# A change to a kernel

A Trainium2 kernel in Tile. Each change is traced through the code before it is run; then its result is given, and at the end why.

## The inputs

From the reference program:

~~~python
D_MODEL = 1024
BATCH = 1
SEQ = 512
DEPTH = 2
DEC_BATCH = 8
DEC_SEQ = 4
PAST_LEN = 1024
PAGE_SIZE = 128
N_A_LAYERS = DEPTH // 2
N_B_LAYERS = DEPTH - N_A_LAYERS
SSM_INNER = 2 * D_MODEL
SSM_HEAD_DIM = 64
SSM_HEADS = SSM_INNER // SSM_HEAD_DIM
SSM_GROUPS = 4
SSM_HEADS_PER_GROUP = SSM_HEADS // SSM_GROUPS
SSM_STATE = 128
CONV_WIDTH = 4
CONV_DIM = SSM_INNER + 2 * SSM_GROUPS * SSM_STATE
SSM_CHUNK = 128
SSM_IN_DIM = SSM_INNER + CONV_DIM + SSM_HEADS
ATT_HEAD_DIM = 128
KV_HEADS = D_MODEL // ATT_HEAD_DIM
WINDOWS = (128, 512, 2048)
DILATIONS = (1, 4, 16)
N_DIL_GROUPS = len(WINDOWS)
Q_HEADS = N_DIL_GROUPS * KV_HEADS
Q_WIDTH = Q_HEADS * ATT_HEAD_DIM
ATT_WIDTH = KV_HEADS * ATT_HEAD_DIM
B_IN_DIM = Q_WIDTH + ATT_WIDTH
WINDOW_MAX = max(WINDOWS)
N_BUCKETS = 32
MAX_DISTANCE = WINDOW_MAX
NORM_EPS = 1e-5
NEG_INF = -1e30
kernel_name = "yoco_ssd_dilated_window_step"
_drawn_inputs = setup_inputs
def setup_inputs(seed: int = 0) -> dict:
    key = jax.random.key(seed)
    ks = jax.random.split(key, 24)
    nrm = jax.random.normal
    f32 = jnp.float32
    n_old = min(WINDOW_MAX, PAST_LEN)
    dt0 = jnp.exp(jax.random.uniform(ks[0], (N_A_LAYERS, SSM_HEADS), f32)
                  * (math.log(0.1) - math.log(0.001)) + math.log(0.001))
    return {
        "x_prompt": nrm(ks[1], (BATCH, SEQ, D_MODEL), f32),
        "x_sample": nrm(ks[2], (DEC_BATCH, DEC_SEQ, D_MODEL), f32),
        "state_ssm": 0.5 * nrm(ks[3], (N_A_LAYERS, DEC_BATCH, SSM_HEADS, SSM_HEAD_DIM, SSM_STATE), f32),
        "state_conv": nrm(ks[4], (N_A_LAYERS, DEC_BATCH, CONV_WIDTH - 1, CONV_DIM), f32),
        "cache_kv": nrm(ks[5], (DEC_BATCH, n_old, 2, KV_HEADS, ATT_HEAD_DIM), f32),
        "a_norm": 1.0 + 0.02 * nrm(ks[6], (N_A_LAYERS, D_MODEL), f32),
        "a_w_in": nrm(ks[7], (N_A_LAYERS, D_MODEL, SSM_IN_DIM), f32) * D_MODEL ** -0.5,
        "a_conv_w": nrm(ks[8], (N_A_LAYERS, CONV_WIDTH, CONV_DIM), f32) * CONV_WIDTH ** -0.5,
        "a_conv_b": 0.02 * nrm(ks[9], (N_A_LAYERS, CONV_DIM), f32),
        "a_dt_bias": dt0 + jnp.log(-jnp.expm1(-dt0)),
        "a_A_log": jnp.log(jax.random.uniform(ks[10], (N_A_LAYERS, SSM_HEADS), f32, 1.0, 16.0)),
        "a_D": 1.0 + 0.02 * nrm(ks[11], (N_A_LAYERS, SSM_HEADS), f32),
        "a_gate_norm": 1.0 + 0.02 * nrm(ks[12], (N_A_LAYERS, SSM_INNER), f32),
        "a_w_out": nrm(ks[13], (N_A_LAYERS, SSM_INNER, D_MODEL), f32) * SSM_INNER ** -0.5,
        "rel_bias": 0.5 * nrm(ks[14], (N_BUCKETS, Q_HEADS), f32),
        "kv_norm": 1.0 + 0.02 * nrm(ks[15], (D_MODEL,), f32),
        "w_kv": nrm(ks[16], (D_MODEL, 2 * ATT_WIDTH), f32) * D_MODEL ** -0.5,
        "b_norm": 1.0 + 0.02 * nrm(ks[17], (N_B_LAYERS, D_MODEL), f32),
        "b_w_in": nrm(ks[18], (N_B_LAYERS, D_MODEL, B_IN_DIM), f32) * D_MODEL ** -0.5,
        "b_w_out": nrm(ks[19], (N_B_LAYERS, ATT_WIDTH, D_MODEL), f32) * ATT_WIDTH ** -0.5,
        "final_norm": 1.0 + 0.02 * nrm(ks[20], (D_MODEL,), f32),
    }
def setup_inputs(seed=0):
    import zlib
    import numpy as np
    out = dict(_drawn_inputs(seed))
    spreads = {}
    factors = {'a_D': 5.432, 'a_gate_norm': 4.046, 'kv_norm': 2.857, 'b_norm': 8.0, 'final_norm': 2.95}
    for name, (base, spread) in spreads.items():
        noise = np.random.default_rng([zlib.crc32(name.encode()), seed]).standard_normal(out[name].shape)
        drawn = base * np.exp(spread * noise) if base else spread * noise
        out[name] = __import__('jax').numpy.asarray(drawn.astype(out[name].dtype))
    for name, factor in factors.items():
        out[name] = (out[name] * factor).astype(out[name].dtype)
    return out
~~~

## The kernel

This version passes the check below. Parts that the changes do not touch are left out, as marked.

~~~python
import math
from contextlib import ExitStack
import numpy as np
import concourse.bacc as bacc
import concourse.bass as bass
import concourse.tile as tile
from concourse import mybir
from concourse._compat import with_exitstack
from concourse.masks import make_identity
F32 = mybir.dt.float32
F32R = mybir.dt.float32r
AF = mybir.ActivationFunctionType
ALU = mybir.AluOpType
AX = mybir.AxisListType
D = 1024
SEQ = 512
NB = 8
TS = 4
T = SEQ + NB * TS
HA = 256
HB = T - HA
KD = D // 128
NH = 32
HP = 64
NG = 4
NST = 128
INNER = 2048
CONV = 3072
NCT = CONV // 128
ATH = 8
PAST = 1024
NU = 640
SK = NU + TS
V0N = 32 * 63
V1N = 160
VN = V0N + 2 * V1N
EPS = 1e-5
NEG = -1e30
SLAB = 13
Z_AT = {1: range(2, 4), 2: range(4, 6), 3: range(6, 16)}
IN_ORDER = []
for _g in range(4):
    IN_ORDER += [("x", 16 + _g), ("x", 20 + _g)] + [("x", 4 * _g + _i) for _i in range(4)]
    if _g == 0:
        IN_ORDER[3:3] = [("z", 0), ("z", 1)]
    IN_ORDER += [("z", _i) for _i in Z_AT.get(_g, ())]
OCN = 1
POOL_A = (0, 1, 2, 3)
POOL_B = (0, 1, 2)
PRO, OFF, PACE = 9, 8, (57, 62, 64, 44)
LA, FA, FB = 2, 14, 15
def _bucket(dist):
    n = np.maximum(dist, 0)
    nf = np.maximum(n, 1).astype(np.float32)
    large = 16 + (np.log(nf / np.float32(16.0)) / np.float32(math.log(2048 / 16)) * np.float32(16.0)).astype(np.int32)
    return np.where(n < 16, n, np.minimum(large, 31))
def _one_hot(dist, valid):
    oh = np.zeros((33, dist.size), np.float32)
    d = np.where(valid, dist, 0).reshape(-1)
    v = valid.reshape(-1)
    col = np.arange(d.size)
    oh[_bucket(d)[v], col[v]] = 1.0
    oh[32, col[~v]] = 1.0
    return oh
def _union():
    low = np.arange(512)
    return np.concatenate([low[low % 16 < TS], np.arange(512, PAST)])
def _bias_one_hots():
# ... lines 69 to 81 left out
    for dil, nw in ((1, 128), (4, 128), (16, 128)):
        for t in range(TS):
            dd = PAST + t - pos
            smp.append(_one_hot(dd, (dd >= 0) & (dd % dil == 0) & (dd // dil <= nw)))
    return np.concatenate(parts, 1), np.stack(smp, 1)
def _consts():
# ... lines 88 to 112 left out
):
    nc = tc.nc
    dma = nc.sync.dma_start
    pinned = [False]
    def pin(ins):
        if pinned[0]:
            tc.keep_in_program_order(ins)
    hold = tc.keep_in_program_order
    def mm(*a, **k):
        pin(nc.tensor.matmul(*a, **k))
    def transpose(*a):
        pin(nc.tensor.transpose(*a))
    const = ctx.enter_context(tc.tile_pool(name="const", bufs=1))
    slab = ctx.enter_context(tc.tile_pool(name="slab", bufs=SLAB))
    wpool = ctx.enter_context(tc.tile_pool(name="wpool", bufs=2))
    psum = ctx.enter_context(tc.tile_pool(name="psum", bufs=1, space=bass.MemoryType.PSUM))
    dram = ctx.enter_context(tc.tile_pool(name="dram", bufs=1, space=bass.MemoryType.DRAM))
    def half(name, dt=F32, shape=(128, 4, T)):
        return slab.tile(list(shape), dt, name=name, tag="s")
    def pj(name, cols=512):
        return psum.tile([128, cols], F32, name=name, tag="pj", bufs=3)
    def pss(name, shape=(128, 512)):
        return psum.tile(list(shape), F32, name=name, tag="ss", bufs=5)
    def f32(ap):
        return ap.bitcast(F32)
    x_t = [half("x0"), half("x1")]
    gn = const.tile([128, 56], F32, name="gn")
# ... lines 140 to 142 left out
    ident = const.tile([128, 128], F32, name="ident")
    make_identity(nc, ident)
    ones = const.tile([128, 128], F32, name="ones")
    nc.vector.memset(ones, 1.0)
    inv = const.tile([128, 2], F32, name="inv")
    nc.vector.memset(inv[:, 0:1], 1.0 / D)
    nc.vector.memset(inv[:, 1:2], 0.25 / INNER)
    inv_d, inv_i = inv[:, 0:1], inv[:, 1:2]
    epst = const.tile([128, 1], F32, name="epst")
    nc.vector.memset(epst, EPS)
    warm = const.tile([128, 1], F32, name="warm")
    nc.scalar.activation(warm, epst, AF.Sqrt)
    csts = const.tile([128, 166], F32, name="csts")
    nc.gpsimd.dma_start(csts, cst)
    tri, smask, sel, hls = csts[:, 0:128], csts[:, 128:144], csts[:, 144:160], csts[:, 160:166]
    def fetch_w(src):
        raw = wpool.tile([128, 8, 128], F32, name="wraw", bufs=3)
        dma(raw, src)
        return raw
    def split_w(raw, both=None, lo_eng=nc.vector, fixed=False):
        if both is None:
            hi = wpool.tile([128, 8, 128], F32R, name="whi", bufs=2)
            lo = wpool.tile([128, 8, 128], F32R, name="wlo", bufs=2)
        else:
            hi, lo = both[:, 0], both[:, 1]
        a = nc.scalar.activation(hi, raw, AF.Copy)
        b = lo_eng.tensor_tensor(lo, raw, f32(hi), op=ALU.subtract)
        if fixed:
            hold(a)
            hold(b)
        return hi, lo
    def load_w(src, both=None, lo_eng=nc.vector):
        raw = fetch_w(src)
        with tc.high_priority():
            return split_w(raw, both, lo_eng)
    def hi_lo_rows(out, src, c, rows=128):
        nc.scalar.activation(out, src, AF.Copy, scale=hls[0:rows, c + 1:c + 2])
        nc.vector.scalar_tensor_tensor(out, src, hls[0:rows, c:c + 1], f32(out), op0=ALU.mult, op1=ALU.add)
    def thrice(dst, src):
        nc.gpsimd.tensor_copy(dst[:, :, 0:3 * TS].rearrange("p b (r c) -> p b r c", r=3),
                              src.rearrange("p (b c) -> p b c", c=TS)[:, :, None, :].to_broadcast([128, src.shape[1] // TS, 3, TS]))
    def proj_steps(p, ws, act_h, act_l, c0, c1, k0=0, k1=None):
        n = len(ws) * 8
        o = p[:, 0:c1 - c0]
        for k in range(k0, n if k1 is None else k1):
            hi, lo = ws[k // 8]
            ah, al = act_h[k // 4][:, k % 4, c0:c1], act_l[k // 4][:, k % 4, c0:c1]
            mm(o, hi[:, k % 8, :], ah, start=k == 0, stop=False)
            yield
            mm(o, hi[:, k % 8, :], al, start=False, stop=False)
            yield
            mm(o, lo[:, k % 8, :], ah, start=False, stop=k == n - 1)
            yield
    def full(*a, **k):
        for _ in proj_steps(*a, **k):
            pass
    BLK = (0, 128, 256, 384, T - 128)
    def ms_add(ms, sq, inv, first, last):
        for b, c0 in enumerate(BLK):
            mm(ms[:, b:b + 1], sq[:, c0:c0 + 128], inv, start=first and b == 0, stop=last, skip_group_check=True)
    def rstd_of(ms):
        sd = const.tile([128, 5], F32, name="sd", bufs=2)
# ... lines 205 to 215 left out
        rs = const.tile([128, T], F32, name="rstd", tag="rstd", bufs=2)
# ... lines 217 to 219 left out
    def rstd_fin(ms, n, b0s, dg, scale=1.0, later=False, keep=lambda ins: ins):
        nb = len(b0s)
        sd = const.tile([128, 5], F32, name="sd", bufs=2)
# ... lines 223 to 228 left out
        def spread():
            rp = pss("rp")
            mm(rp[:, 0:n], ones, dg[:, 0:n], start=True, stop=True)
            return rp
        return spread if later else spread()
    h1d = dram.tile([128, KD, T], F32, name="h1d")
    bvd = dram.tile([8, 32, VN], F32, name="bvd")
    bsd = dram.tile([8, 3, TS, SK], F32, name="bsd")
    acd = dram.tile([128, 128], F32, name="acd")
    ecd = dram.tile([128, 128], F32, name="ecd")
    asd = dram.tile([NH, 32], F32, name="asd")
    esd = dram.tile([NH, 32], F32, name="esd")
    eld = dram.tile([12, NH], F32, name="eld")
    vnd = dram.tile([NB, TS, ATH, 128], F32, name="vnd")
    def dap(t, off, ap):
        a = t[:]
        return bass.AP(tensor=a.tensor, offset=a.offset + off, ap=ap)
    actx = ExitStack()
    wk = actx.enter_context(tc.tile_pool(name="wk_a", bufs=2))
    ac = actx.enter_context(tc.tile_pool(name="ac", bufs=1))
    def tt(name, cols=T):
        return wk.tile([128, cols], F32, name=name, tag="t", bufs=4)
# ... lines 251 to 258 left out
    wd = wk.tile([128, 8, 32], F32, name="wd", bufs=1)
    dma(wd, w_dt)
    dcs = ac.tile([128, 2], F32, name="dcs")
# ... lines 262 to 265 left out
    cvp = ac.tile([128, NCT, 5], F32, name="cvp")
    dma(cvp, convp)
    scv = ac.tile([128, NCT, NB, 3], F32, name="scv")
    dma(scv, sconv)
    dsk = ac.tile([128, 16], F32, name="dsk")
    dma(dsk, dskip)
    cvo = ac.tile([128, NCT, 27], F32, name="cvo")
    sqx = [half("sqx0"), half("sqx1")]
    def x_square(i, c0, c1):
        hold(nc.scalar.activation(sqx[i][:, :, c0:c1], x_t[i][:, :, c0:c1], AF.Square))
    def x_sum(i, c0, c1):
        sq = sqx[i][:, :, c0:c1]
        hold(nc.vector.tensor_tensor(sq[:, 0:2], sq[:, 0:2], sq[:, 2:4], op=ALU.add))
        hold(nc.vector.tensor_tensor(sq[:, 0], sq[:, 0], sq[:, 1], op=ALU.add))
    def x_means(ms, i, c0, c1, one=False):
        n = c1 - c0
        b0s = [min(128 * b, n - 128) for b in range((n + 127) // 128)]
        for b, b0 in enumerate(b0s):
            mm(ms[:, b:b + 1], sqx[i][:, 0, c0 + b0:c0 + b0 + 128], inv_d, start=i + b == 0, stop=one or i == 1,
               skip_group_check=True)
        return ms, n, b0s
    def evac(o, p, rs):
        if rs is None:
            nc.scalar.copy(o, p)
        else:
            hold(nc.vector.tensor_tensor(o, p, rs, op=ALU.mult))
    def by_row(t, c0):
        return t[:, c0:c0 + NB * TS].rearrange("p (b c) -> p b c", c=TS)
    def conv_in(ti, pa, rs=None):
        cb = tt("cb", 3 + SEQ + NB * 7)
        cs = cb[:, 3 + SEQ:].rearrange("p (b c) -> p b c", c=7)
        nc.gpsimd.memset(cb[:, 0:3], 0.0)
        nc.gpsimd.tensor_copy(cs[:, :, 0:3], scv[:, ti])
        evac(cb[:, 3:3 + HA], pa[:, 0:HA], None if rs is None else rs[:, 0:HA])
        return cb, cs
    def conv_in2(cbs, pb, rs=None):
        cb, cs = cbs
        evac(cb[:, 3 + HA:3 + SEQ], pb[:, 0:SEQ - HA], None if rs is None else rs[:, HA:SEQ])
        evac(cs[:, :, 3:7], by_row(pb, SEQ - HA), None if rs is None else by_row(rs, SEQ))
    first = [16, 20, 0]
    def part(t, k, c0, c1):
        return t[k // 4][:, k % 4, c0:c1]
    def raw_high(k0, k1, c0, c1):
        for k in range(k0, k1):
            hold(nc.scalar.activation(part(x_h, k, c0, c1), part(x_t, k, c0, c1), AF.Copy, scale=g_a[:, k:k + 1]))
    def raw_low(k0, k1, c0, c1):
        for k in range(k0, k1):
            hold(nc.vector.scalar_tensor_tensor(part(x_l, k, c0, c1), part(x_t, k, c0, c1), g_a[:, k:k + 1],
                                                f32(part(x_h, k, c0, c1)), op0=ALU.mult, op1=ALU.subtract))
    def x_mul(k0, k1, c0, c1):
        for k in range(k0, k1):
            xk = part(x_t, k, c0, c1)
            hold(nc.vector.scalar_tensor_tensor(xk, xk, g_a[:, k:k + 1], rs_x[:, c0:c1], op0=ALU.mult, op1=ALU.mult))
    def x_high(c0, c1):
        for k in range(KD):
            hold(nc.scalar.activation(part(x_h, k, c0, c1), part(x_t, k, c0, c1), AF.Copy))
    def x_low(c0, c1, pool):
        for k in range(KD):
            hold((nc.gpsimd if k in pool else nc.vector).tensor_tensor(
                part(x_l, k, c0, c1), part(x_t, k, c0, c1), f32(part(x_h, k, c0, c1)), op=ALU.subtract))
    def passes(p, w, c0, c1, one=True, two=True, low_last=False):
        hi, lo = w
        o = p[:, 0:c1 - c0]
        second, third = ((lo, x_h), (hi, x_l)) if low_last else ((hi, x_l), (lo, x_h))
        for k in range(KD if one else 0):
            mm(o, hi[:, k, :], part(x_h, k, c0, c1), start=k == 0, stop=False)
            mm(o, second[0][:, k, :], part(second[1], k, c0, c1), start=False, stop=False)
        for k in range(KD if two else 0):
            mm(o, third[0][:, k, :], part(third[1], k, c0, c1), start=False, stop=k == KD - 1)
    def sums_of(c0, c1):
        ms = pss("ms")
        for i in range(2):
            sums = x_means(ms, i, c0, c1)
        return sums
    dga, dgb = tt("dgx"), tt("dgx")
    rs_x = const.tile([128, T], F32, name="rstd", tag="rstd", bufs=2)
# ... lines 342 to 392 left out
    tok = ac.tile([128, 6, 3, NH], F32, name="tok")
    dec = ac.tile([128, 12, NH], F32, name="dec")
    nega = ac.tile([128, 1], F32, name="nega")
    dp = [None]
    def dt_proj():
        dp[0] = pss("dp")
        for k in range(KD):
            for j in range(4):
                xk = x_t[k // 4][:, k % 4, :]
                o = dp[0][32 * j:32 * j + 32]
                mm(o[:, 0:128], wd[:, k, :], xk[:, 128 * j:128 * j + 128], start=k == 0, stop=False, skip_group_check=True)
                mm(o[:, 128:136], wd[:, k, :], xk[:, SEQ + 8 * j:SEQ + 8 * j + 8], start=False, stop=k == KD - 1,
                   skip_group_check=True)
    def dt_chain():
# ... lines 407 to 437 left out
        dma(dec, dap(eld, 0, [[0, 128], [1, 12 * NH]]))
        nc.gpsimd.memset(pads, 0.0)
        for i, s in enumerate((t2, t0, t4)):
            for r in range(2):
# ... lines 442 to 456 left out
    def conv(ti, pa, pb, out):
        cbs = conv_in(ti, pa)
        conv_in2(cbs, pb)
        conv_out(ti, cbs, out)
    def conv_out(ti, cbs, out):
        cb, cs = cbs
        nc.gpsimd.tensor_copy(cvo[:, ti, 0:3], cb[:, SEQ:SEQ + 3])
        nc.gpsimd.tensor_copy(cvo[:, ti, 3:27].rearrange("p (b c) -> p b c", c=3), cs[:, :, 4:7])
        n = SEQ + NB * 7
        o = tt("co", n)
# ... lines 467 to 474 left out
    def samp(a):
        v = a[:, SEQ + 3:SEQ + 4]
        return bass.AP(tensor=v.tensor, offset=v.offset, ap=[v.ap[0], [7, NB], [1, TS]])
    def bc(ap, n):
        return ap[:, :, None].to_broadcast([ap.shape[0], ap.shape[1], n])
    BT, CT = half("BT"), half("CT")
# ... lines 481 to 483 left out
    ssq = ac.tile([128, T], F32, name="ssq")
    def conv_dst(ti):
        if ti >= 16:
            return (BT if ti < 20 else CT)[:, ti % 4, :]
        if ti % 4 == 0:
            xs_t[ti // 4] = half("xs")
        return xs_t[ti // 4][:, ti % 4, :]
    def conv_tile(ti, w):
        pa, pb = pj("pa"), pj("pb")
        yield from proj_steps(pa, [w], x_h, x_l, 0, HA)
        yield from proj_steps(pb, [w], x_h, x_l, HA, T)
        conv(ti, pa[:, 0:HA], pb[:, 0:HB], conv_dst(ti))
    def z_part(g, i, th, p, c0, c1):
        p = p[:, 0:c1 - c0]
        nc.scalar.activation(th[:, c0:c1], p, AF.Tanh, scale=0.5)
        nc.vector.scalar_tensor_tensor(uz_t[g][:, i, c0:c1], th[:, c0:c1], 1.0, p, op0=ALU.add, op1=ALU.mult)
    def z_tile(zi, w):
        g, i = zi // 4, zi % 4
        if i == 0:
            uz_t[g] = half("uz")
        th = tt("zth")
        for c0, c1 in ((0, HA), (HA, T)):
            p = pj("pa" if c0 == 0 else "pb")
            yield from proj_steps(p, [w], x_h, x_l, c0, c1)
            z_part(g, i, th, p, c0, c1)
        z_done[g] = i + 1
        if g in v_done:
            gate_mul_a(g, i)
    def gate_skip(g):
        v, xs = v_t[g], xs_t[g]
        for i in range(4):
            vi = v[:, i, :]
            nc.vector.scalar_tensor_tensor(vi, xs[:, i, :], dsk[:, 4 * g + i:4 * g + i + 1], vi, op0=ALU.mult, op1=ALU.add)
        v_done.add(g)
        for i in range(z_done.get(g, 0)):
            gate_mul_a(g, i)
    def gate_mul_a(g, i):
        vi, uz = v_t[g][:, i, :], uz_t[g][:, i, :]
        last = g == 3
        (nc.vector if last else nc.gpsimd).tensor_tensor(vi, vi, uz, op=ALU.mult)
        if g == 0 and i == 0:
            nc.scalar.activation(ssq, vi, AF.Square)
            return
        sq = tt("sq")
        nc.scalar.activation(sq, vi, AF.Square)
        if last and i == 3:
            sq_last.append(sq)
        else:
            nc.gpsimd.tensor_tensor(ssq, ssq, sq, op=ALU.add)
    sq_last = []
    grp = {}
    def ssm_chunk(g, c):
        if c == 0:
            v_t[g] = half("v")
            grp[g] = {"st": None}
        xs, v, G = xs_t[g], v_t[g], grp[g]
        hs = slice(8 * g, 8 * g + 8)
        cc = slice(c * 128, (c + 1) * 128)
        m_t = wk.tile([128, 8, 128], F32, name="m", bufs=2)
        dma(m_t, dap(acd, (32 * c + 8 * g) * 128, [[0, 128], [128, 8], [1, 128]]))
        for h in range(8):
            nc.scalar.activation(m_t[:, h, :], m_t[:, h, :], AF.Relu, scale=-1.0,
                                 bias=tok[:, c, 0, 8 * g + h:8 * g + h + 1])
        nc.scalar.activation(m_t, m_t, AF.Exp, scale=-1.0)
        cbp = pss("cbp")
        transpose(cbp[:, 128:256], BT[:, g, cc], ident)
        mm(cbp[:, 0:128], BT[:, g, cc], CT[:, g, cc], start=True, stop=True)
        xp = pss("xp", (128, 4, 128))
        for i in range(4):
            transpose(xp[:, i, :], xs[:, i, cc], ident)
        bt = wk.tile([128, 128], F32, name="btok")
        nc.scalar.copy(bt, cbp[:, 128:256])
        xph = xp.rearrange("p a (h d) -> p (a h) d", d=HP)
        xdt = wk.tile([128, 8, HP], F32, name="xdt", tag="xd", bufs=3)
        nc.vector.tensor_tensor(xdt, xph, bc(tok[:, c, 1, hs], HP), op=ALU.mult)
        xdd = wk.tile([128, 8, HP], F32, name="xdd", tag="xd", bufs=3)
        nc.vector.tensor_tensor(xdd, xph, bc(tok[:, c, 2, hs], HP), op=ALU.mult)
        cbm = wk.tile([128, 128], F32, name="cbm")
        nc.vector.tensor_tensor(cbm, cbp[:, 0:128], tri, op=ALU.mult)
        nc.vector.tensor_tensor(m_t, m_t, cbm[:, None, :].to_broadcast([128, 8, 128]), op=ALU.mult)
        ea = None
        if c:
            ea = wk.tile([128, 4, 128], F32, name="ea", bufs=1)
            for s in range(2):
                dma(ea[64 * s:64 * s + 64], dap(ecd, (32 * c + 8 * g + s) * 128, [[0, 64], [256, 4], [1, 128]]))
        yield
        csp = pss("csp", (128, 8, HP))
        mm(csp.rearrange("p a b -> p (a b)"), bt, xdd.rearrange("p a b -> p (a b)"), start=True, stop=True)
        st = G["st"]
        sn = wk.tile([128, 8, HP], F32, name="st")
        if c:
            nc.gpsimd.tensor_tensor(sn, st, bc(dec[:, c, hs], HP), op=ALU.mult)
            nc.vector.tensor_tensor(sn, csp, sn, op=ALU.add)
            yo = pss("yo", (128, 4, 128))
            for i in range(4):
                mm(yo[:, i, :], st[:, 2 * i:2 * i + 2, :].rearrange("p a b -> p (a b)"), CT[:, g, cc],
                   start=True, stop=True)
            nc.vector.tensor_tensor(ea, yo, ea, op=ALU.mult)
        else:
            nc.scalar.copy(sn, csp)
        G["st"] = sn
        yd = pss("yd", (128, 4, 128))
        for i in range(4):
            for s in range(2):
                mm(yd[64 * s:64 * s + 64, i, :], xdt[:, 2 * i + s, :], m_t[:, 2 * i + s, :], start=True, stop=True)
        if c == 0:
            nc.scalar.copy(v[:, :, cc], yd)
        else:
            nc.vector.tensor_tensor(v[:, :, cc], yd, ea, op=ALU.add)
        if c == 3:
            nc.scalar.dma_start(ssmP[:, 512 * g:512 * g + 512], sn.rearrange("p a b -> p (a b)"))
    def ssm_quad(g, q):
        xs, v, G = xs_t[g], v_t[g], grp[g]
        hs = slice(8 * g, 8 * g + 8)
        if q == 0:
            bp = wk.tile([128, 2, 4, 32], F32, name="bp", bufs=1)
            cp = wk.tile([128, 2, 4, 32], F32, name="cp", bufs=1)
            nc.gpsimd.memset(bp, 0.0)
            thrice(bp.rearrange("p q j c -> p (q j) c"), BT[:, g, SEQ:T])
            nc.gpsimd.memset(cp, 0.0)
            nc.gpsimd.tensor_copy(cp.rearrange("p q j c -> p (q j) c")[:, :, 0:TS],
                                  CT[:, g, SEQ:T].rearrange("p (b c) -> p b c", c=TS))
            as_ = wk.tile([128, 8, 32], F32, name="as", bufs=1)
            dma(as_, dap(asd, 8 * g * 32, [[0, 128], [32, 8], [1, 32]]))
            es = wk.tile([128, 4, 32], F32, name="es", bufs=1)
# ... lines 609 to 614 left out
        for jp in range(2):
            s_t.append(wk.tile([128, 2, 512], F32, name="s0", bufs=2))
            dma(s_t[jp], s0[g, :, 4 * q + 2 * jp:4 * q + 2 * jp + 2, :])
        xpd = wk.tile([128, 4, 4, 32], F32, name="xpd", bufs=1)
        nc.gpsimd.memset(xpd, 0.0)
        for i in range(4):
            thrice(xpd[:, i], xs[:, i, SEQ + 16 * q:SEQ + 16 * q + 16])
# ... lines 622 to 631 left out
        bt = wk.tile([128, 128], F32R, name="btr", bufs=1)
        hi_lo_rows(bt, cbp[:, 128:256], 0)
        cbm = wk.tile([128, 16], F32, name="cbs")
        with tc.high_priority():
            nc.vector.tensor_tensor(cbm, cbp[:, 0:16], smask, op=ALU.mult)
        yos = wk.tile([128, 512], F32, name="yos", bufs=1)
        nc.scalar.copy(yos, yo)
        xph = xp.rearrange("p a (h d) -> p (a h) d", d=HP)
        xdt = wk.tile([128, 8, HP], F32, name="xdt", tag="xd", bufs=3)
        with tc.high_priority():
            nc.vector.tensor_tensor(xdt, xph, bc(tok[:, 4 + q, 1, hs], HP), op=ALU.mult)
        xdd = wk.tile([128, 8, HP], F32, name="xdd", tag="xd", bufs=3)
        with tc.high_priority():
            nc.vector.tensor_tensor(xdd, xph, bc(tok[:, 4 + q, 2, hs], HP), op=ALU.mult)
        xr = wk.tile([128, 8, HP], F32R, name="xr", bufs=1)
        hi_lo_rows(xr, xdd, 2)
        ms = wk.tile([128, 8, 16], F32, name="ms")
        nc.vector.tensor_tensor(ms, as_[:, :, sq_], bc(tok[:, 4 + q, 0, hs], 16), op=ALU.subtract)
        nc.vector.tensor_scalar(ms, ms, 0.0, None, op0=ALU.min)
# ... lines 651 to 664 left out
        tmp = wk.tile([128, 4, 4, TS], F32, name="ytmp")
# ... lines 666 to 669 left out
        def update(j):
            up = pss("up", (128, 8, HP))
            mm(up.rearrange("p a b -> p (a b)"), bt[32 * j:32 * j + 32, :],
               xr[32 * j:32 * j + 32].rearrange("p a b -> p (a b)"), start=True, stop=True)
            sv = s_t[j // 2][:, j % 2, :].rearrange("p (a b) -> p a b", b=HP)
            nc.vector.tensor_tensor(sv, up, sv, op=ALU.add)
            if j % 2:
                nc.scalar.dma_start(ssmS[g, :, 4 * q + j - 1:4 * q + j + 1, :], s_t[j // 2])
# ... lines 678 to 681 left out
    def v_split(g, i):
        gg = g_gate[:, 4 * g + i:4 * g + i + 1]
        if i == 0:
            v_h[g], v_l[g] = half("vh", F32R), half("vl", F32R)
        nc.scalar.activation(v_h[g][:, i, :], v_t[g][:, i, :], AF.Copy, scale=gg)
        nc.vector.scalar_tensor_tensor(v_l[g][:, i, :], v_t[g][:, i, :], gg, f32(v_h[g][:, i, :]),
                                       op0=ALU.mult, op1=ALU.subtract)
    v_h, v_l = [None] * 4, [None] * 4
    def filler_a():
        nxt = load_w(w_in[5])
        for i, (kind, t) in enumerate(IN_ORDER):
            if i < 5:
                continue
            w = nxt
            if i + 1 < len(IN_ORDER):
                nxt = load_w(w_in[i + 1])
            yield from (conv_tile if kind == "x" else z_tile)(t, w)
            if kind == "x" and t == 3:
                yield from tok_transposes()
            if kind == "z" and t in (13, 14):
                for j in range(4):
                    v_split(t - 13, j)
    def run(n):
        for _ in range(n):
            if next(fill, 0) == 0:
                return
    units = [(f, (g, i)) for g in range(4) for f, i in
             ((ssm_chunk, 0), (ssm_chunk, 1), (ssm_quad, 0), (ssm_chunk, 2), (ssm_chunk, 3), (ssm_quad, 1))]
    conv_in2(cbs[2], pb2, rs_x)
# ... lines 711 to 728 left out
    live = []
    for u in range(len(units) + 1):
        pace = PACE[min(u, len(units) - 1) // 6]
        if u < len(units):
            live.append(units[u][0](*units[u][1]))
            next(live[u])
        run(pace // 2)
        if u:
            next(live[u - 1], 0)
            run(pace - pace // 2)
            next(live[u - 1], 0)
            if u == len(units):
                run(10000)
            if u % 6 == 0:
# ... lines 743 to 747 left out
    for g in (2, 3):
        for i in range(4):
            v_split(g, i)
    ms = pss("ms")
    actx.close()
    bctx = ExitStack()
    wk = bctx.enter_context(tc.tile_pool(name="wk_b", bufs=2))
    h1 = [wk.tile([128, 4, T], F32, name=f"h1_{i}", bufs=1) for i in range(2)]
    def perm(ap, n):
        return ap.rearrange("p (n i r) -> p n r i", n=n, r=4)
    def blk(ap, n):
        return ap.rearrange("p (n r i) -> p n r i", n=n, r=4)
    h_h = [half("hh0", F32R), half("hh1", F32R)]
    h_l = [half("hl0", F32R), half("hl1", F32R)]
    hss = wk.tile([128, T], F32, name="hss", bufs=1)
    sqs = [None]
    def h1_tile(m, pa, pb):
        xk = wk.tile([128, T], F32, name="xk", bufs=2)
        dma(xk, xT[:, m, :])
        hm = h1[m // 4][:, m % 4, :]
        nc.vector.tensor_tensor(blk(hm[:, 0:HA], 2), perm(pa[:, 0:HA], 2), perm(rs_v[:, 0:HA], 2), op=ALU.mult)
        nc.vector.tensor_tensor(blk(hm[:, HA:SEQ], 2), perm(pb[:, 0:SEQ - HA], 2), perm(rs_v[:, HA:SEQ], 2), op=ALU.mult)
        nc.vector.tensor_tensor(hm[:, SEQ:T], pb[:, SEQ - HA:HB], rs_v[:, SEQ:T], op=ALU.mult)
        nc.vector.tensor_tensor(blk(hm[:, 0:SEQ], 4), blk(hm[:, 0:SEQ], 4), perm(xk[:, 0:SEQ], 4), op=ALU.add)
        nc.vector.tensor_tensor(hm[:, SEQ:T], hm[:, SEQ:T], xk[:, SEQ:T], op=ALU.add)
        hh, hl = h_h[m // 4][:, m % 4, :], h_l[m // 4][:, m % 4, :]
        nc.scalar.activation(hh, hm, AF.Copy, scale=g_kv[:, m:m + 1])
        nc.vector.scalar_tensor_tensor(hl, hm, g_kv[:, m:m + 1], f32(hh), op0=ALU.mult, op1=ALU.subtract)
        if m == 0:
            nc.scalar.activation(hss, hm, AF.Square)
            return
        sq = wk.tile([128, T], F32, name="sqb", bufs=2)
        nc.scalar.activation(sq, hm, AF.Square)
        if m < KD - 1:
            nc.gpsimd.tensor_tensor(hss, hss, sq, op=ALU.add)
        sqs[0] = sq
    def load_out(m):
        return [load_w(w_out[m, :, 0:8, :]), load_w(w_out[m, :, 8:16, :])]
    def bias_tables():
        rl = wk.tile([66, 96], F32, name="rl", tag="tv", bufs=1)
        relt = wk.tile([66, 96], F32R, name="relt", bufs=1)
        for i in range(2):
            dma(rl[33 * i:33 * i + 33, :], rel.rearrange("p a b -> p (a b)"))
        hi_lo_rows(relt, rl, 4, 66)
        relt = relt.rearrange("p (a b) -> p a b", a=3)
        def hot(t_, src):
            for i in range(2):
                nc.gpsimd.dma_start(t_[33 * i:33 * i + 33], src)
        def fetch(q):
            oh = wk.tile([66, 2 * SK], F32R, name="oh", tag="tb", bufs=2)
            if q < 2:
                oh = oh[:, 0:VN // 2]
                hot(oh, ohp[:, q * (VN // 2):(q + 1) * (VN // 2)])
            elif q < 8:
                oh = oh.rearrange("p (a b) -> p a b", a=2)
                hot(oh, ohs[:, 2 * q - 4:2 * q - 2, :])
            return oh
        nxt = fetch(0)
        yield
        for q in range(8):
            oh, nxt = nxt, fetch(q + 1)
            if q < 2:
                ov = wk.tile([32, VN // 2], F32, name="ov", tag="tv", bufs=1)
                c = 0
                while c < VN // 2:
                    a = q * (VN // 2) + c
                    g, end = (0, V0N) if a < V0N else (1, V0N + V1N) if a < V0N + V1N else (2, VN)
                    n = min(504, end - a, VN // 2 - c)
                    bp_ = pss("bvp")
                    mm(bp_[0:32, 0:n], relt[:, g, :], oh[:, c:c + n], start=True, stop=True)
                    nc.vector.tensor_copy(ov[:, c:c + n], bp_[0:32, 0:n])
                    c += n
                    yield
                dma(bvd[:, :, q * (VN // 2):(q + 1) * (VN // 2)], ov[0:8, None, :].to_broadcast([8, 32, VN // 2]))
                continue
            bsr = wk.tile([32, 2, SK], F32, name="bsr", tag="tv", bufs=1)
            g, t = divmod(2 * q - 4, TS)
            for i in range(2):
                b0, b1 = pss("bs0"), pss("bs1")
                mm(b0[0:32, 0:512], relt[:, g, :], oh[:, i, 0:512], start=True, stop=True)
                mm(b1[0:32, 0:SK - 512], relt[:, g, :], oh[:, i, 512:SK], start=True, stop=True)
                nc.vector.tensor_copy(bsr[:, i, 0:512], b0[0:32])
                nc.scalar.copy(bsr[:, i, 512:SK], b1[0:32, 0:SK - 512])
                yield
            dma(bsd[:, g, t:t + 2, :], bsr[0:8])
    tables = bias_tables()
    nxt = load_out(0)
    prev = None
    for m in range(KD):
        w = nxt
        pa, pb = pj("pa"), pj("pb")
        if m == 0:
            full(pa, w, v_h, v_l, 0, HA, 0, 12)
            full(pb, w, v_h, v_l, HA, T, 0, 12)
            full(pa, w, v_h, v_l, 0, HA, 12, 15)
            full(pb, w, v_h, v_l, HA, T, 12, 15)
            ms_add(ms, ssq, inv_i, True, False)
            ms_add(ms, sq_last[0], inv_i, False, True)
            full(pa, w, v_h, v_l, 0, HA, 15)
            full(pb, w, v_h, v_l, HA, T, 15)
            nxt = load_out(1)
            prev = pa, pb
            continue
        if m == 1:
            full(pa, w, v_h, v_l, 0, HA, 0, 5)
            rs_v = rstd_of(ms)
            h1_tile(0, *prev)
            full(pa, w, v_h, v_l, 0, HA, 5)
        else:
            full(pa, w, v_h, v_l, 0, HA)
        if m + 1 < KD:
            nxt = load_out(m + 1)
        full(pb, w, v_h, v_l, HA, T)
        h1_tile(m, pa, pb)
        next(tables, 0)
    KT = [half("kt0"), half("kt1")]
    Vb = [half("vb0", shape=(128, 4, 4, 128)), half("vb1", shape=(128, 4, 4, 128))]
    Vr = [half("vr0", shape=(128, 4, 4, 128)), half("vr1", shape=(128, 4, 4, 128))]
    vsn = wk.tile([32, ATH, 128], F32, name="vsn", bufs=1)
    def v_out(h, pa, pb):
        vt = wk.tile([128, T], F32, name="vt", bufs=3)
# ... lines 869 to 882 left out
    def regroup():
        for i, r, n in moves[0:3]:
            nc.gpsimd.dma_start(Vr[i][32 * n:32 * n + 32, r], Vb[i][32 * r:32 * r + 32, n])
        del moves[0:3]
    def k_out(h, pa, pb):
        kt = KT[h // 4][:, h % 4, :]
        nc.vector.tensor_tensor(kt[:, 0:HA], pa[:, 0:HA], rs_h[:, 0:HA], op=ALU.mult)
        nc.vector.tensor_tensor(kt[:, HA:T], pb[:, 0:HB], rs_h[:, HA:T], op=ALU.mult)
        dma(kvT[:, h, :], kt)
        yield
    order = [(v_out, h, 8 + h) for h in range(ATH)] + [(k_out, h, h) for h in range(ATH)]
    nxt = load_w(wkv[8])
    prev = iter(())
    for i, (f, h, wi) in enumerate(order):
        w = [nxt]
        pa, pb = pj("pa"), pj("pb")
        if i == 0:
            full(pa, w, h_h, h_l, 0, HA, 0, 7)
            nxt = load_w(wkv[order[1][2]])
            full(pb, w, h_h, h_l, HA, T, 0, 7)
            full(pa, w, h_h, h_l, 0, HA, 7)
            ms = pss("ms")
            ms_add(ms, hss, inv_d, True, False)
            ms_add(ms, sqs[0], inv_d, False, True)
            full(pb, w, h_h, h_l, HA, T, 7)
            prev = pa, pb
            continue
        if i == 1:
            full(pa, w, h_h, h_l, 0, HA, 0, 5)
            rs_h = rstd_of(ms)
            prev = v_out(0, *prev)
            next(prev)
            full(pa, w, h_h, h_l, 0, HA, 5)
        else:
            full(pa, w, h_h, h_l, 0, HA, 0, 5)
            next(prev, 0)
            full(pa, w, h_h, h_l, 0, HA, 5)
        if i + 1 < len(order):
            nxt = load_w(wkv[order[i + 1][2]])
        full(pb, w, h_h, h_l, HA, T, 0, 4)
# ... lines 923 to 935 left out
    b_h, b_l = [half("bh0", F32R)], [half("bl0", F32R)]
    b_h.append(half("bh1", F32R))
    b_l.append(half("bl1", F32R))
    for k in range(KD):
        tmp = wk.tile([128, T], F32, name="hb", bufs=4)
# ... lines 941 to 949 left out
    wk = bctx.enter_context(tc.tile_pool(name="wk_d", bufs=2))
    y_t = [half("y0"), half("y1")]
    o_s = half("os", shape=(128, 2, ATH, 128))
    lse = wk.tile([128, 16], F32, name="lse", bufs=1)
    lsm = wk.tile([128, 16], F32, name="lsm", bufs=1)
    u_s = wk.tile([128, ATH, NB * TS], F32, name="us", bufs=1)
    y_s = wk.tile([128, ATH, NB * TS], F32, name="ys", bufs=1)
    qpad = [wk.tile([128, NB, 32], F32, name=f"qpad{i}", bufs=1) for i in range(2)]
    sbt = wk.tile([128, SK], F32, name="sbt", bufs=1)
    for t_ in qpad + [sbt]:
        nc.gpsimd.memset(t_, 0.0)
    scale = 1.0 / math.sqrt(128.0)
    qp_t = {}
    y_h, y_l = [None, None], [None, None]
    def q_proj(h, g, w):
        if g == 0:
            qp_t[h] = wk.tile([128, 3, SEQ], F32, name="qp", bufs=2)
        qp, qs = qp_t[h], qpad[h % 2]
        pa, pb = pj("pa"), pj("pb")
        yield from proj_steps(pa, [w], b_h, b_l, 0, HA)
        nc.scalar.activation(qp[:, g, 0:HA], pa[:, 0:HA], AF.Copy, scale=scale)
        yield from proj_steps(pb, [w], b_h, b_l, HA, T)
        nc.scalar.activation(qp[:, g, HA:SEQ], pb[:, 0:SEQ - HA], AF.Copy, scale=scale)
        nc.scalar.activation(qs[:, :, TS * g:TS * g + TS], pb[:, SEQ - HA:HB].rearrange("p (b t) -> p b t", t=TS),
                             AF.Copy, scale=scale)
    def gate_proj(h, w):
        u = y_t[1][:, 3, 0:SEQ] if h == 7 else wk.tile([128, SEQ], F32, name="u", bufs=1)
        for c0, c1 in ((HA, T), (0, HA)):
            p = pj("pa" if c0 == 0 else "pb")
            yield from proj_steps(p, [w], b_h, b_l, c0, c1)
            for o, q in ((u[:, c0:min(c1, SEQ)], p[:, 0:HA]), (u_s[:, h, :], p[:, SEQ - HA:HB]))[0:1 if c0 == 0 else 2]:
                nc.scalar.activation(o, q, AF.Tanh, scale=0.5)
                nc.vector.scalar_tensor_tensor(o, o, 1.0, q, op0=ALU.add, op1=ALU.mult)
            if h == 6:
                assert h in att_done
                gates[h] = u
                gate_mul(h, c0, min(c1, SEQ))
                if c0:
                    sample_y()
# ... lines 989 to 991 left out
    def gate_mul(h, c0=0, c1=SEQ):
        if h not in gates or h not in att_done:
            return
        yt = y_t[h // 4][:, h % 4, c0:c1]
        nc.vector.scalar_tensor_tensor(yt, yt, 0.5, gates[h][:, c0:c1], op0=ALU.mult, op1=ALU.mult)
        if h in (3, 4):
            y_h[h // 4], y_l[h // 4] = half("yh", F32R), half("yl", F32R)
        for hh in range(0 if h == 3 else h, h + 1 if h > 2 else 0):
            y_split(hh, c0, c1)
    gates, att_done = {}, set()
    def split2(dh, dl, src):
        nc.scalar.activation(dh, src, AF.Copy)
        nc.vector.tensor_tensor(dl, src, f32(dh), op=ALU.subtract)
    def y_split(h, c0, c1):
        i, k = h // 4, h % 4
        split2(y_h[i][:, k, c0:c1], y_l[i][:, k, c0:c1], y_t[i][:, k, c0:c1])
    def bias_tile(h):
        bt = wk.tile([128, 512], F32, name="bt", bufs=2)
        for r in range(4):
            dma(bt[32 * r:32 * r + 32, 0:256].rearrange("p (a c) -> p a c", c=32),
                dap(bvd, h * 32 * VN + r * 8 * 63 + 31, [[VN - 1, 32], [63, 8], [1, 32]]))
            dma(bt[32 * r:32 * r + 32, 256:512].rearrange("p (a c) -> p a c", a=2),
                dap(bvd, h * 32 * VN + V0N + 31, [[VN - 1, 32], [V1N, 2], [1, 128]]))
        return bt
    def attend(h, n):
# ... lines 1017 to 1031 left out
        s_ = wk.tile([128, 512], F32, name="s", bufs=3)
        mx = wk.tile([128, 4], F32, name="mx", bufs=4)
# ... lines 1034 to 1049 left out
        pt = wk.tile([128, 3, 128], F32, name="pt", bufs=2)
# ... lines 1051 to 1060 left out
        on = wk.tile([128, 128], F32, name="on", bufs=1)
# ... lines 1062 to 1077 left out
    def sample_bias(h):
        for j in range(4):
            dma(sbt[32 * j:32 * j + 12, :], dap(bsd, h * 12 * SK, [[SK, 12], [1, SK]]))
    def sample(h, q):
# ... lines 1082 to 1085 left out
        vn = wk.tile([TS, 4, 128], F32, name="vn", bufs=1)
        dma(vn, dap(vnd, h * 128 + 4 * q * TS * ATH * 128, [[ATH * 128, TS], [TS * ATH * 128, 4], [1, 128]]))
        s1, s2 = pss("s1"), pss("s2")
        for jp in range(2):
            kc = wk.tile([128, 2, NU], F32, name="kc", bufs=2)
# ... lines 1091 to 1098 left out
        ss = wk.tile([128, SK], F32, name="ss", bufs=1)
        mx = wk.tile([128, 4], F32, name="mxs", bufs=2)
# ... lines 1101 to 1106 left out
        nc.scalar.activation(ss, ss, AF.Exp, bias=mx[:, 2:3], accum_out=lsm[:, i16:i16 + 1])
        nc.gpsimd.tensor_copy(lse[:, i16:i16 + 1], mx[:, 2:3])
        nc.vector.reciprocal(mx[:, 3:4], lsm[:, i16:i16 + 1])
        vc = []
        for jp in range(2):
            vc.append(wk.tile([128, 2, 5, 128], F32, name="vc", bufs=2))
# ... lines 1113 to 1118 left out
        wt = wk.tile([128, 6, 128], F32, name="wt", bufs=1)
# ... lines 1120 to 1124 left out
        for i in range(6):
            for j in range(4):
                rows = slice(32 * j, 32 * j + 32)
                if i < 5:
                    mm(so[rows, :], wt[:, i, rows], vc[j // 2][:, j % 2, i, :], start=i == 0, stop=False, skip_group_check=True)
                else:
                    mm(so[rows, :], wt[0:TS, 5, rows], vn[:, j, :], start=False, stop=True, skip_group_check=True)
        nc.scalar.activation(o_s[:, q, h, :], so, AF.Copy, scale=mx[:, 3:4])
    def combine():
# ... lines 1134 to 1144 left out
        def all_groups(a):
            return a[:, None, :, :].to_broadcast([16, 3, 4, TS])
# ... lines 1147 to 1158 left out
        cmw = sbt[:, 0:272].rearrange("p (a b) -> p a b", b=16)
        ws, cm = cmw[:, 16, :], cmw[:, 0:16, :]
        nc.vector.tensor_copy(ws, lp2[:, 0:16])
        nc.vector.tensor_tensor(cm, sel[:, None, :].to_broadcast([128, 16, 16]), bc(ws, 16), op=ALU.mult)
        yield
        oc = pss("oc", (128, ATH, 2, 16))
        for h in range(ATH):
            for q in range(2):
                mm(oc[:, h, q, :], o_s[:, q, h, :], cm[:, 2 * h + q, :], start=True, stop=True)
                if OCN and q % 2:
                    run(OCN)
        nc.scalar.copy(y_s, oc.rearrange("p h q c -> p h (q c)"))
        sample_y()
    def sample_y():
        if len(late_smp) == 1:
            nc.vector.scalar_tensor_tensor(y_s, y_s, 0.5, u_s, op0=ALU.mult, op1=ALU.mult)
            for i in range(2):
                split2(y_h[i][:, :, SEQ:T], y_l[i][:, :, SEQ:T], y_s[:, 4 * i:4 * i + 4, :])
        late_smp.append(1)
    op_t, op_n, bt_t, late_att, late_smp = {}, {}, {}, [], []
    tiles = []
    for h in range(1, ATH):
        tiles += [(q_proj, (h, g), 3 * h + g) for g in range(3)]
        if h in (2, 4):
            tiles.append((gate_proj, (h // 2 - 1,), 23 + h // 2))
    tiles += [(gate_proj, (h,), 24 + h) for h in (2, 3, 4, 7, 5, 6)]
    def filler():
        nxt = load_w(wb[tiles[0][2]])
        for i, (f, a, _) in enumerate(tiles):
            w = nxt
            if i + 1 < len(tiles):
                nxt = load_w(wb[tiles[i + 1][2]])
            yield from f(*a, w)
        yield from out_proj()
    def out_proj():
# ... lines 1194 to 1200 left out
        def get(m):
            if m < KD and m not in wos:
                wos[m] = load_w(wo[m], None if m < 2 else half("wo", F32R, (128, 2, 8, 128)), nc.gpsimd)
        def norm_sum(part, c0, c1):
            n = c1 - c0
            b0s = (0, 128, n - 128) if n > 256 else (0, 128)
            ms = pss("ms")
            for s_ in (0, 1):
                for b, b0 in enumerate(b0s):
                    mm(ms[:, b:b + 1], (accs, tmps)[s_][part if s_ == 0 else 1][:, b0:b0 + 128], inv_d,
                       start=s_ == 0 and b == 0, stop=s_ == 1, skip_group_check=True)
            return ms, n, b0s
        def norm_mul(sums, part, c0, c1):
            ms, n, b0s = sums
            rs = rstd_fin(ms, n, b0s, dgs[part])
            for m in range(0, KD, 2):
                hm = h2[m // 4][:, m % 4:m % 4 + 2, c0:c1]
                nc.vector.tensor_tensor(hm, hm, rs[:, None, 0:n].to_broadcast([128, 2, n]), op=ALU.mult)
                dma(yT[:, m:m + 2, c0:c1], hm)
        get(0)
        parts = ((HA, T), (0, HA))
        for part, (c0, c1) in enumerate(parts):
            n = c1 - c0
            acc = accs[part]
            for m in range(KD):
                get(m + 1)
                p = pj("pa")
                yield from proj_steps(p, [wos[m]], y_h, y_l, c0, c1)
                if part and m == 0:
                    sums = norm_sum(0, *parts[0])
                if part and m == 1:
                    norm_mul(sums, 0, *parts[0])
                hm = h2[m // 4][:, m % 4, c0:c1]
                sq = acc if m == 0 else tmps[m % 2]
                nc.vector.tensor_tensor(hm, p[:, 0:n], hm, op=ALU.add)
                nc.scalar.activation(sq[:, 0:n], hm, AF.Square)
                if 0 < m < KD - 1:
                    nc.gpsimd.tensor_tensor(acc[:, 0:n], acc[:, 0:n], sq[:, 0:n], op=ALU.add)
                nc.scalar.activation(hm, hm, AF.Copy, scale=g_f[:, m:m + 1])
        norm_mul(norm_sum(1, *parts[1]), 1, *parts[1])
    def run(n):
        for _ in range(n):
            if next(fill, 0) == 0:
                return
    units = [(f, (h, i)) for h in range(ATH - 1) for f, i in
             ((attend, 0), (sample, 0), (attend, 1), (attend, 2), (sample, 1), (attend, 3))]
    units += [(attend, (7, 2)), (sample, (7, 0)), (sample, (7, 1)), (attend, (7, 3)), (combine, ()), (attend, (7, 0)), (attend, (7, 1))]
    for g in range(3):
        for _ in q_proj(0, g, load_w(wb[g])):
            pass
    fill = filler()
    live = []
    for u in range(len(units) + LA + 1):
        i = u - LA
        if i >= 1:
            next(live[i - 1], 0)
        if 0 <= i < len(units):
            next(live[i], 0)
            run(FA)
            next(live[i], 0)
        if u < len(units):
            f, a = units[u]
            if f is attend and a[0] not in bt_t:
                bt_t[a[0]] = bias_tile(a[0])
            live.append(f(*a))
            next(live[u])
        run(FB)
    run(10000)
    bctx.close()
_IN = ("xT", "w_in", "w_dt", "w_out", "wkv", "wb", "wo", "gains", "convp", "dconst", "dskip", "sconv", "s0", "ck", "cv",
       "rel", "ohp", "ohs", "cst", "seg")
_OUT = {
    "yT": (128, KD, T),
    "kvT": (128, 16, T),
    "convT": (128, NCT, 27),
# ... lines 1276 to 1278 left out
def _pack(i):
    i = {k: np.asarray(v) for k, v in i.items()}
    def wtiles(w, k):
        n = w.shape[1] // 128
        return w.reshape(k, 128, n, 128).transpose(2, 1, 0, 3)
    def cols(v):
        return v.reshape(-1, 128).T
    x = np.concatenate([i["x_prompt"].reshape(SEQ, D), i["x_sample"].reshape(NB * TS, D)], 0)
    wa = i["a_w_in"][0]
    order = [t + 16 if k == "x" else t for k, t in IN_ORDER]
    wb = wtiles(i["b_w_in"][0], KD)
    border = [8 * g + h for h in range(ATH) for g in range(3)] + list(range(24, 32))
    cache = i["cache_kv"][:, _union()]
    ck = cache[:, :, 0].reshape(2, 4, NU, ATH, 128).transpose(3, 0, 4, 1, 2)
    cv = cache[:, :, 1].reshape(2, 4, 5, 128, ATH, 128).transpose(4, 0, 3, 1, 2, 5)
    rel = np.concatenate([i["rel_bias"], np.full((1, 24), NEG, np.float32)], 0).reshape(33, 3, 8)
    rel = np.concatenate([rel, np.zeros((33, 3, 24), np.float32)], 2)
    ohp, ohs = _bias_one_hots()
    cst, seg = _consts()
    out = {
        "xT": x.T.reshape(KD, 128, T).transpose(1, 0, 2),
        "w_in": wtiles(wa[:, :5120], KD)[order],
        "w_dt": wa[:, 5120:].reshape(KD, 128, NH).transpose(1, 0, 2),
        "w_out": wtiles(i["a_w_out"][0], 16),
        "wkv": wtiles(i["w_kv"], KD),
        "wb": wb[border],
        "wo": wtiles(i["b_w_out"][0], KD),
        "gains": np.concatenate([cols(i["a_norm"][0]), cols(i["a_gate_norm"][0]), cols(i["kv_norm"]),
                                 cols(i["b_norm"][0]), cols(i["final_norm"]), np.zeros((128, 8), np.float32)], 1),
        "convp": np.concatenate([i["a_conv_w"][0], i["a_conv_b"]], 0).reshape(5, NCT, 128).transpose(2, 1, 0),
        "dconst": np.tile(np.stack([i["a_dt_bias"][0], i["a_A_log"][0]], 1), (4, 1)),
# ... lines 1310 to 1321 left out
def _unpack(r):
# ... lines 1323 to 1325 left out
    yp[inv] = yt[:SEQ]
    kv = r["kvT"].transpose(2, 1, 0).reshape(T, 2, ATH, 128)
    kvp = np.empty((SEQ, 2, ATH, 128), np.float32)
    kvp[inv] = kv[:SEQ]
    cv = r["convT"].transpose(2, 1, 0).reshape(27, CONV)
    sp = r["ssmP"].reshape(NST, NH, HP).transpose(1, 2, 0)
    ss = r["ssmS"].reshape(NG, NST, NB, 8, HP).transpose(2, 0, 3, 4, 1)
    return (
# ... lines 1334 to 1338 left out
        np.ascontiguousarray(cv[3:]).reshape(1, NB, 3, CONV),
        kvp.reshape(1, SEQ, 2, ATH, 128),
        np.ascontiguousarray(kv[SEQ:]).reshape(NB, TS, 2, ATH, 128),
    )
def kernel(**inputs):
    from concourse.bass_utils import run_bass_kernel_spmd
    arrays = _pack(inputs)
    nc = bacc.Bacc("TRN2", target_bir_lowering=False, num_devices=1)
    ins = [nc.dram_tensor(k, arrays[k].shape, mybir.dt.from_np(arrays[k].dtype), kind="ExternalInput").ap() for k in _IN]
    outs = [nc.dram_tensor(k, s, F32, kind="ExternalOutput").ap() for k, s in _OUT.items()]
    with tile.TileContext(nc) as tc:
        tile_yoco_step(tc, *ins, *outs)
    r = run_bass_kernel_spmd(nc, [arrays], core_ids=[0])
    return _unpack(r.results[0])
~~~

## The check

Each version is built for the chip and then run in the instruction-level simulator with its race detector on. The run must end, and the outputs must be finite and agree with the reference within bounds. A version can fail by a data race, a semaphore race, a deadlock, NaN or inf, wrong values, a read of memory that it has not written, or a refusal by the build. The simulator fills memory that was never written with NaN and refuses most reads of bytes that still belong to an earlier tile. Tile gives a tile its slot at its first write; tiles of one tag take their slots in the order in which the code first writes them, while other ready work may be reordered; a deadlock over slots is found when the kernel is built.

## Change 1, to the kernel above

~~~diff
--- before.py
+++ after.py
@@ -44,7 +44,7 @@
     if _g == 0:
         IN_ORDER[3:3] = [("z", 0), ("z", 1)]
     IN_ORDER += [("z", _i) for _i in Z_AT.get(_g, ())]
-OCN = 1
+OCN = 4
 POOL_A = (0, 1, 2, 3)
 POOL_B = (0, 1, 2)
 PRO, OFF, PACE = 9, 8, (57, 62, 64, 44)
@@ -526,11 +526,7 @@
             return
         sq = tt("sq")
         nc.scalar.activation(sq, vi, AF.Square)
-        if last and i == 3:
-            sq_last.append(sq)
-        else:
-            nc.gpsimd.tensor_tensor(ssq, ssq, sq, op=ALU.add)
-    sq_last = []
+        nc.gpsimd.tensor_tensor(ssq, ssq, sq, op=ALU.add)
     grp = {}
     def ssm_chunk(g, c):
         if c == 0:
@@ -760,7 +756,6 @@
     h_h = [half("hh0", F32R), half("hh1", F32R)]
     h_l = [half("hl0", F32R), half("hl1", F32R)]
     hss = wk.tile([128, T], F32, name="hss", bufs=1)
-    sqs = [None]
     def h1_tile(m, pa, pb):
         xk = wk.tile([128, T], F32, name="xk", bufs=2)
         dma(xk, xT[:, m, :])
@@ -778,9 +773,7 @@
             return
         sq = wk.tile([128, T], F32, name="sqb", bufs=2)
         nc.scalar.activation(sq, hm, AF.Square)
-        if m < KD - 1:
-            nc.gpsimd.tensor_tensor(hss, hss, sq, op=ALU.add)
-        sqs[0] = sq
+        (nc.gpsimd if m < KD - 1 else nc.vector).tensor_tensor(hss, hss, sq, op=ALU.add)
     def load_out(m):
         return [load_w(w_out[m, :, 0:8, :]), load_w(w_out[m, :, 8:16, :])]
     def bias_tables():
@@ -841,8 +834,7 @@
             full(pb, w, v_h, v_l, HA, T, 0, 12)
             full(pa, w, v_h, v_l, 0, HA, 12, 15)
             full(pb, w, v_h, v_l, HA, T, 12, 15)
-            ms_add(ms, ssq, inv_i, True, False)
-            ms_add(ms, sq_last[0], inv_i, False, True)
+            ms_add(ms, ssq, inv_i, True, True)
             full(pa, w, v_h, v_l, 0, HA, 15)
             full(pb, w, v_h, v_l, HA, T, 15)
             nxt = load_out(1)
@@ -902,8 +894,7 @@
             full(pb, w, h_h, h_l, HA, T, 0, 7)
             full(pa, w, h_h, h_l, 0, HA, 7)
             ms = pss("ms")
-            ms_add(ms, hss, inv_d, True, False)
-            ms_add(ms, sqs[0], inv_d, False, True)
+            ms_add(ms, hss, inv_d, True, True)
             full(pb, w, h_h, h_l, HA, T, 7)
             prev = pa, pb
             continue
@@ -1165,8 +1156,9 @@
         for h in range(ATH):
             for q in range(2):
                 mm(oc[:, h, q, :], o_s[:, q, h, :], cm[:, 2 * h + q, :], start=True, stop=True)
-                if OCN and q % 2:
+                if q:
                     run(OCN)
+                    ahead[0] += OCN
         nc.scalar.copy(y_s, oc.rearrange("p h q c -> p h (q c)"))
         sample_y()
     def sample_y():
@@ -1238,8 +1230,11 @@
                     nc.gpsimd.tensor_tensor(acc[:, 0:n], acc[:, 0:n], sq[:, 0:n], op=ALU.add)
                 nc.scalar.activation(hm, hm, AF.Copy, scale=g_f[:, m:m + 1])
         norm_mul(norm_sum(1, *parts[1]), 1, *parts[1])
+    ahead = [0]
     def run(n):
-        for _ in range(n):
+        m = min(n, ahead[0]) if n > OCN else 0
+        ahead[0] -= m
+        for _ in range(n - m):
             if next(fill, 0) == 0:
                 return
     units = [(f, (h, i)) for h in range(ATH - 1) for f, i in
~~~

### Trace

1. The diff, hunk by hunk.
   - `OCN` goes from 1 to 4.
   - `gate_mul_a`: every square is now added into `ssq` on `nc.gpsimd`. `sq_last` and its list are gone (tags `t` and the `ssq` tile).
   - `h1_tile`: `sqs` is gone. The m = 7 square is added into `hss` on `nc.vector`.
   - m == 0 of the out projection: one `ms_add(ms, ssq, inv_i, True, True)` replaces two calls (PSUM tag `ss`).
   - i == 0 of the kv projection: the same with `hss`.
   - `combine`: `run(OCN)` after each q = 1, plus `ahead[0] += OCN`.
   - `run`: calls with n > OCN give back up to `ahead[0]` steps. `ahead = [0]` is new.

2. `ssq`. The first write is `nc.scalar.activation(ssq, vi, AF.Square)` at g = 0, i = 0. All 15 others now go through `nc.gpsimd.tensor_tensor(ssq, ssq, sq, op=ALU.add)`, an SBUF-only op, legal on GpSimd. Is the last square lost? No: the (3,3) add is emitted by `gate_mul_a` before `ms_add` reads `ssq`, and Tile orders the matmul after it. Each `sq` slot of tag `t` is freed by its add, sooner than before. The GpSimd neighbours are elementwise adds on the same partitions, so each core reads only what it wrote.

3. `ms_add(..., True, True)`. It runs b = 0..4 with `start=first and b == 0, stop=last`.
   - Could b = 1 erase b = 0? Only b = 0 carries the start flag. The Trainium skill's PSUM page says that flag clears the bits of the whole 2 KiB bank without touching data, so b = 1..4 find clear bits and overwrite their own columns.
   - Before, the second call added onto these columns; now one sum of all squares gives the same total.
   - `skip_group_check=True` covers the stop flags. Settled.

4. `hss`. m = 0 writes by Square, m = 1..6 add on GpSimd, m = 7 adds on VectorE with both inputs in SBUF from partition 0. `ms_add(ms, hss, inv_d, True, True)` is emitted in the kv loop after `h1_tile(7, ...)`. Can the tensor queue stall for ever on it? The add needs only `pa`, `pb` of m = 7, whose matmuls precede it, so no cycle arises.

5. Name scope for `ahead`. `combine` uses a closure name assigned before `units`. No `combine` generator is advanced before the loop, so the name exists. The earlier `run` of the first phase does not use it.

6. What the filler steps are. `proj_steps` with one weight tile has n = 8 and three yields per k: 24 steps. `q_proj` and `gate_proj` each call it twice: 48. Tiles: 7 heads × 3 = 21, plus gates 0 and 1, plus six gates = 29. So 29 × 48 = 1392 steps, and step 1393 finishes `gate_proj(6)` and enters `out_proj()`, whose first steps emit matmuls on `y_h[0][:, k, HA:T]` and `y_l[0]`. Setup lines 1194 to 1200 of `out_proj` are left out.

7. Where the units stand. There are 42 + 7 = 49 units; 42 is attend (7,2), 43 and 44 are the samples, 45 attend (7,3), 46 `combine`. The loop at u runs `run(FA)`, 14 steps, for 0 ≤ u − 2 < 49, and `run(FB)`, 15 steps, always.
   - u = 0: 15. u = 1: 30.
   - u = 2: 30 + 29 = 59.
   - u = 24: 30 + 23 × 29 = 697.
   - After u = 47: 30 + 46 × 29 = 1364.

8. When `combine` emits the oc matmuls. `next(live[46])` happens first at u = 46 and next at u = 48, ahead of that trip's `run(FA)`. The printed `yield` stands before `oc = pss("oc", ...)`, so oc is emitted at u = 48 at the earliest, with 1364 steps done. Lines 1134 to 1144 and 1147 to 1158 are left out; a further yield there would only make it later.

9. Does the filler reach `out_proj` inside that loop?
   - Before the change: 8 × `run(1)`, steps 1365 to 1372, still inside `gate_proj(6)`.
   - Now: 8 × `run(4)`. h = 0: 1365 to 1368. h = 4: 1381 to 1384. h = 6: 1389 to 1392. h = 7: 1393 to 1396.
   - In `run(4)`, `n > OCN` is false, so nothing is given back there. The refund comes only at the following `run(FA)`, too late.

10. Who writes the columns read at 1393? `passes` is not involved; `out_proj` takes parts `((HA, T), (0, HA))`, so the first operand is `y_h[0][:, 0, 256:544]`.
    - Columns 256:512 come from `y_split` through `gate_mul`.
    - Columns 512:544 come only from `split2(y_h[i][:, :, SEQ:T], ...)` in `sample_y`, and only at the call where `len(late_smp) == 1`.
    - The first call comes from `gate_proj(6)` after its c0 = HA half, at step 1369: length 0, so it only appends.
    - The second is the last line of `combine`, after `nc.scalar.copy(y_s, ...)`, hence after step 1396 in code order.
    - So the matmuls of steps 1393 to 1396 (k = 0 hi·yh, hi·yl, lo·yh, and k = 1 hi·yh) are traced before any write of columns 512:544.

11. Does Tile repair it? Tile's dependencies follow the order of the code. With the read first, the later split is a write after read and waits for the matmul. The matmul therefore reads 32 columns of a slab slot (tag `s`, 13 bufs, reused from earlier tiles) that `yh` has not written.

12. The remaining place: the refund. The 32 steps are skipped over the later `run(14)` and `run(15)` calls, and `run(10000)` still has far more than the 384 `out_proj` steps. No filler step is lost.

13. Weighing. The norm-sum changes of steps 2 to 4 hold. The pacing change moves four `out_proj` matmuls ahead of the sample split, fixed by emission order on any schedule, with a margin of four steps that only left-out yields could absorb. The forecast is a refused read of bytes that `y_h` and `y_l` have not written.

Verdict before the run: it reads memory that it has not written, or goes out of bounds (chance of passing: 7 in 100).

### Result

The version read memory that it had not written, or went out of bounds.

~~~text
RuntimeError: Attempt to read data for sbuf tensor yh_10669 (id: 975) accessed memory that's potentially conflicting with
  - kt0_5734 (line 131, id: 548)
~~~

## Trying a fix

Step 10 found this fault. The refused tile `yh_10669` (id 975) is `y_h[0]`; columns 512:544 are read before `sample_y` splits into them. The bytes therefore still belong to `kt0_5734` (line 131, id 548), an earlier tile of the slab. The repair must hold `out_proj` until both `sample_y` calls.

~~~diff
--- before.py
+++ after.py
@@ -1182,4 +1182,6 @@
                 nxt = load_w(wb[tiles[i + 1][2]])
             yield from f(*a, w)
+        while len(late_smp) < 2:
+            yield
         yield from out_proj()
     def out_proj():
~~~

The filler now spends empty steps until the second `sample_y` has appended, so every `out_proj` matmul is emitted after the split, wherever `combine` yields. `OCN = 4` and the refund stay. Up to four steps become empty if the oc matmuls start after step 1364, more if later; `run(10000)` has room for all 384 real ones. What remains is slot order on `pj` and `ss`, and values in the new norm sums. Chance of passing: 88 in 100.

The patched version passed the check.

The run confirms that holding `out_proj` closes the refused read; the patched version was not run on a chip. It cures the fault: the matmuls now follow the split. "is `y_h[0]`" goes past the message, which names only `yh`; that tile follows from step 1393. At least four of the 32 steps inside `combine` become empty, yet `ahead[0]` counts them all, so as many real steps are deferred. No other printed place needs mending.

## Why change 1 failed

The rule is that Tile orders conflicting accesses by the traced code, so `out_proj`'s reads of columns 512:544 must be traced after the second `sample_y`. Before the change `run(1)` stopped at 1372, or at 1386 if `combine` yielded once more, both short of the 1393rd step. Only that count kept the read behind the split in the traced code.

A chip would be harmed too: the matmul would read stale `kt0` data, and the split would follow it (not run).

The trace in hindsight. The forecast was right, by the right cause. Steps 9 and 10 decided it, and the recount agrees with them.

Step 4 is false in "needs only `pa`, `pb` of m = 7": `h1_tile` also reads `rs_v`, the loaded `xk` and the running `hss`; none of these depends on the later matmul, so its finding stands. Step 2 is false in "sooner than before" for each `sq`: only the last square, (3,3), is freed sooner, since the other fourteen were already freed by their adds; its finding stands too. It is also false in "The GpSimd neighbours are elementwise adds": they include multiplies, such as the one of `vi` for g < 3, and copies and memsets. The printed ones that touch these tiles start at the same partition as the add, so that finding stands as well.

Step 13 is false in "that only left-out yields could absorb": a further yield starts the oc matmuls later, as step 8 says, and so puts more of `out_proj` ahead of the split. One that moved them past `run(FA)` would start them at 1378 and reach 1410. The forecast needed no doubt on that account.

To carry over. When a change alters how many filler steps run inside a unit, count the steps up to each place where the filler crosses into a stage that reads what that unit writes at its end; steps given back afterwards do not undo the early reads.
